# A change to a kernel

A Trainium2 kernel in Tile for eight cores. Each change is traced through the code before it is run; then its result is given, and at the end why.

## The inputs

From the reference program:

~~~python
D_MODEL = 1024
BATCH = 1
SEQ = 512
DEPTH = 2
GRID_W = 64
D_FF = 2816
N_AB = (DEPTH + 1) // 2
N_C = DEPTH // 2
D_POOL = D_MODEL // 2
POOL_WINDOWS = (2, 4, 8, 16)
N_POOL_GROUPS = len(POOL_WINDOWS)
POOL_GROUP = D_POOL // N_POOL_GROUPS
D_SSM = D_MODEL - D_POOL
SSM_GROUP = 16
N_SSM_GROUPS = D_SSM // SSM_GROUP
SSM_STATE = 64
N_HEADS = 16
HEAD_DIM = D_MODEL // N_HEADS
D_ATTN = N_HEADS * HEAD_DIM
MAX_KH = 8
KW = 16
RMS_EPS = 1e-6
DT_MIN = 1e-3
DT_MAX = 1e-1
A_RE_MAX = -1e-4
kernel_name = 'hybrid_pool_s5_natten_macaron'
F32 = jnp.float32
_first_inputs = setup_float32
_narrow_inputs = setup_float32
~~~

The reference program's inputs, by name, type and shape, before any split over the cores:

~~~text
x: bfloat16 [1, 512, 1024]
norm_g: bfloat16 [2, 6, 1024]
ffn_w_gate: bfloat16 [2, 2, 1024, 2816]
ffn_w_up: bfloat16 [2, 2, 1024, 2816]
ffn_w_down: bfloat16 [2, 2, 2816, 1024]
ab_w_in: bfloat16 [1, 1024, 1024]
pool_w: bfloat16 [1, 4, 128, 128]
pool_scale: bfloat16 [1, 512]
ssm_A_re: bfloat16 [1, 2, 32, 64]
ssm_A_im: bfloat16 [1, 2, 32, 64]
ssm_log_dt: bfloat16 [1, 2, 32]
ssm_B_re: bfloat16 [1, 2, 32, 64, 16]
ssm_B_im: bfloat16 [1, 2, 32, 64, 16]
ssm_C_re: bfloat16 [1, 2, 32, 16, 64]
ssm_C_im: bfloat16 [1, 2, 32, 16, 64]
ssm_D: bfloat16 [1, 512]
ssm_w_glu: bfloat16 [1, 512, 512]
ssm_b_glu: bfloat16 [1, 512]
ab_w_out: bfloat16 [1, 1024, 1024]
na_w_qkv: bfloat16 [1, 1024, 3072]
na_rpb: bfloat16 [1, 16, 15, 31]
na_w_out: bfloat16 [1, 1024, 1024]
~~~

## The kernel

This version passes the check below. Parts that the changes do not touch are left out, as marked.

~~~python
import math
import ml_dtypes
import numpy as np
import concourse.bass as bass
from concourse import mybir
BF = mybir.dt.bfloat16
F32 = mybir.dt.float32
I32 = mybir.dt.int32
ALU = mybir.AluOpType
ACTF = mybir.ActivationFunctionType
AX = mybir.AxisListType
RG = [list(range(8))]
EPS = 1e-6
D = 1024
FF = 352
KT = [(0, 128), (128, 128), (256, 96)]
BLOCKS = [(0, [0, 1]), (1, [0, 1, 2]), (2, [1, 2, 3]), (3, [2, 3])]
TWO_PI_HI = 6.28125
TWO_PI_LO = 2.0 * math.pi - 6.28125
_8 = ("core_a", "core_b", "hbm")
def input_shard_spec():
    return {
# ... lines 23 to 38 left out
def _consts():
# ... lines 40 to 42 left out
    for b, ws in BLOCKS:
        for w in ws:
            m = np.zeros((8, 16, 8, 16), np.float32)
            for c_ in range(16):
                c = 16 * b + c_
                cs = min(max(c - 8, 0), 48)
                for k_ in range(16):
                    kc = 16 * w + k_
                    if not (cs <= kc < cs + 16):
                        m[:, c_, :, k_] = -1e30
            masks.append(m.reshape(128, 128)[::-1])
# ... lines 54 to 68 left out
def kernel(tc, ins, outs):
    nc = tc.nc
    V, S, G, T = nc.vector, nc.scalar, nc.gpsimd, nc.tensor
# ... lines 72 to 77 left out
    with ExitStack() as es:
        W = es.enter_context(tc.sbuf_pool(name="wts", bufs=1))
        P1 = es.enter_context(tc.sbuf_pool(name="per", bufs=1))
        WK = es.enter_context(tc.sbuf_pool(name="wk", bufs=2))
        PS = es.enter_context(tc.psum_pool(name="ps", bufs=1))
        def ps_gu(dt=F32, shape=None):
            return PS.tile(shape or [128, 512], dt, name="gu", tag="gu", bufs=3)
        def ps_dn(dt=F32, shape=None):
            return PS.tile(shape or [128, 512], dt, name="dn", tag="dn", bufs=3)
        def ps_mx(dt=F32, shape=None):
            return PS.tile(shape or [128, 512], dt, name="mx", tag="mx", bufs=2)
        def warm(n, w=512, ps=None):
            b = ps or ps_dn()
            for i in range(n):
                T.matmul(b[:, 0:w], ones[:], busy[:, 0:w], start=True, stop=True)
        dma = nc.sync.dma_start
        flow, gate = [], [None]
        SYNC = mybir.DependencyInfo(mybir.DependencyClass.Sync, mybir.DependencyReason.DATA)
        def bulk(**kw):
            d = nc.sync.dma_start(**kw)
            if gate[0]:
                tc.add_manual_dep(d.ins, gate[0].ins.name, SYNC, reason="load pacing")
                gate[0] = None
            if len(flow) >= 2:
                tc.add_manual_dep(d.ins, flow[-2].ins.name, SYNC, reason="load pacing")
            flow.append(d)
# ... lines 104 to 106 left out
        xa = P1.tile([64, 1024], BF, name="xa", tag="s_G1")
        dma(out=xa[:], in_=ins["x"][0])
        sm = P1.tile([128, 320], BF, name="sm")
        nc.scalar.dma_start(out=sm[:], in_=small_d[:])
        ident, rev, iota = sm[:, 0:128], sm[:, 128:256], sm[:, 256:320]
        gn = P1.tile([96, 128], BF, name="gn")
        dma(out=gn[:], in_=ins["norm_g"][:].rearrange("l i (k p) -> (l i k) p", p=128))
        ones = P1.tile([128, 128], BF, name="ones")
        V.memset(ones[:], 1.0)
        busy = P1.tile([128, 512], BF, name="busy")
        G.memset(busy[:], 1.0)
        half = P1.tile([128, 64], BF, name="half")
        V.memset(half[:], 0.5)
        ecst = P1.tile([128, 32], F32, name="ecst")
        V.memset(ecst[:], D * EPS)
        ebc = P1.tile([1, 2, 32], BF, name="ebc")
        EB = [ebc, ebc]
        def eps_bf(e, o):
            G.tensor_copy(o[:, 0], e)
            G.tensor_tensor(o[:, 1], e, o[:, 0], ALU.subtract)
        eps_bf(ecst[0:1], ebc)
        mhalf = P1.tile([128, 1], F32, name="mhalf")
        G.memset(mhalf[:], -0.5)
        pr = P1.tile([32, 128], BF, name="pr")
        V.memset(pr[:], 0.0)
        zz = P1.tile([2, 512], BF, name="zz")
        V.memset(zz[:], 0.0)
        ldt_b = P1.tile([128, 8], BF, name="ldt_b")
        def load_rows():
            for j, nm in ((0, "ssm_A_re"), (8, "ssm_A_im")):
                for hh in range(2):
                    nc.sync.dma_start(out=pr[j:j + 8, 64 * hh:64 * hh + 64], in_=ins[nm][0].rearrange("d g p -> (d g) p"))
            nc.sync.dma_start(out=ldt_b[:], in_=ins["ssm_log_dt"][0].rearrange("d g -> (d g)").partition_broadcast(128))
        wg, wu, wd = [], [], []
        def load_ffn(n, dma=bulk, dma2=None):
            l, i = n // 2, n % 2
            g = W.tile([128, 8, FF], BF, name=f"wg{n}", tag=f"wg{n % 3}")
            u = W.tile([128, 8, FF], BF, name=f"wu{n}", tag=f"wu{n % 3}")
            d = W.tile([128, 3, D], BF, name=f"wd{n}", tag=f"wd{n % 3}")
            gs = ins["ffn_w_gate"][l, i].rearrange("(k p) f -> p k f", p=128)
            us = ins["ffn_w_up"][l, i].rearrange("(k p) f -> p k f", p=128)
            def chunk(k0, k1, dma2=None):
                dma(out=g[:, k0:k1], in_=gs[:, k0:k1])
                (dma2 or dma)(out=u[:, k0:k1], in_=us[:, k0:k1])
            def down(after=None):
                ds_ = ins["ffn_w_down"][l, i]
                xs = [dma(out=d[:, k], in_=ds_[k * 128:k * 128 + 128]) for k in range(2)]
                xs.append(dma(out=d[0:96, 2], in_=ds_[256:352]))
                for x in xs if after else ():
                    tc.add_manual_dep(x.ins, after.ins.name, SYNC, reason="load pacing")
            for k in range(0, 4 if dma2 else 8, 2):
                chunk(k, k + 2, dma2)
            def rest(after):
                x = nc.sync.dma_start(out=g[:, 4:8], in_=gs[:, 4:8])
                tc.add_manual_dep(x.ins, after.ins.name, SYNC, reason="load pacing")
                dma(out=u[:, 4:8], in_=us[:, 4:8])
# ... lines 163 to 169 left out
        bst = P1.tile([128, 8, 16], BF, name="bst")
        cn1 = P1.tile([128, 128], BF, name="cn1")
        pr2 = P1.tile([32, 128], BF, name="pr2")
        V.memset(pr2[:], 0.0)
        brow = P1.tile([128, 512], BF, name="brow")
        wip = W.tile([128, 8, 128], BF, name="wip")
        wz = W.tile([128, 8, 128], BF, name="wz")
        wgr = W.tile([128, 64], BF, name="wgr")
        band = W.tile([128, 4, 512], BF, name="band")
# ... lines 179 to 192 left out
        def load_mix0():
            wgl = W.tile([128, 8, 512], BF, name="wgl")
            for r0 in (0, 4):
                bulk(out=wgl[64:128, r0:r0 + 4], in_=ins["ssm_w_glu"][0][r0 * 64:r0 * 64 + 256].rearrange("(r p) n -> p r n", p=64))
            wo0 = W.tile([128, 8, D], BF, name="wo0")
            for r0 in range(0, 8, 2):
                for hh in range(2):
                    o = 512 * hh + r0 * 64
                    bulk(out=wo0[64 * hh:64 * hh + 64, r0:r0 + 2], in_=ins["ab_w_out"][0][o:o + 128].rearrange("(r p) n -> p r n", p=64))
            ld.update(wgl=wgl, wo0=wo0)
        def load_rpb():
            scr = nc.dram_tensor("rpb_scr", [2, 512], BF)
            dma(out=scr[:], in_=zz[:])
            dma(out=scr[:, 16:481], in_=ins["na_rpb"][0].rearrange("h a b -> h (a b)"))
            Tt = [P1.tile([128, 8, 48], BF, name=f"a_T{hh}") for hh in range(2)]
            for hh in range(2):
                base = scr[:]
                for r in range(8):
                    src = bass.AP(base.tensor, base.offset + hh * 512 + r * 31, [[1, 16], [31, 8], [1, 48]])
                    dma(out=Tt[hh][16 * r:16 * r + 16], in_=src)
            ld.update(Tt=Tt)
        def load_mask():
            mask = W.tile([128, 1280], BF, name="mask", tag="wip")
            bulk(out=mask[:], in_=mask_d[:])
            ld.update(mask=mask)
        def load_attn():
            wqkv = W.tile([128, 8, 3, 128], BF, name="wqkv", tag="wgl")
            for j in range(3):
                bulk(out=wqkv[:, :, j], in_=ins["na_w_qkv"][0][:, bass.ds(pid * 128 + 1024 * j, 128)].rearrange("(k p) f -> p k f", p=128))
            ld.update(wqkv=wqkv)
        def load_wo1():
            wo1 = W.tile([128, 8, D], BF, name="wo1")
            for r0 in range(0, 8):
                bulk(out=wo1[:, r0], in_=ins["na_w_out"][0][r0 * 128:r0 * 128 + 128])
            ld.update(wo1=wo1)
        gT = P1.tile([128, 96], F32, name="gT")
        gG = P1.tile([128, 88], F32, name="gG")
        h, AG_, RV, E2, HG = [None] * 2, [None] * 2, [None] * 2, [None] * 2, [None] * 2
        def gb(l, i, src=None):
            c0 = (l * 6 + i) * 8
            return (src or gT)[:, c0:c0 + 8].unsqueeze(2).to_broadcast([128, 8, 32])
        def wk(shape, dt, nm, bufs=2):
            return WK.tile(shape, dt, name=nm, tag=nm, bufs=bufs)
        def bro(y):
            return y[:].unsqueeze(1).to_broadcast([128, 8, 32])
# ... lines 238 to 250 left out
        def sumsq(sq, ss, e=None):
            if e is not None:
                for j in range(2):
                    T.matmul(ss, ones[0:1], e[0:1, j], start=(j == 0), stop=False)
            for k in range(8):
                T.matmul(ss, ones[:], sq[:, k, :], start=(k == 0 and e is None), stop=(k == 7))
            return ss
        def gather(a, src):
            out = WK.tile([128, 8, 8, 32], BF, name="ag", tag=f"ag{a}", bufs=1)
            o3 = out[:].rearrange("p r k t -> p r (k t)")
            with tc.collective(replica_groups=RG, shared_outs=[o3], sems=1, stream=("g", a)) as cc:
                (sem,) = cc.sems
                inc = cc.remote_dma_broadcast_einops(o3, src[:].rearrange("p k t -> p (k t)"), remote_sem=sem, repeat="R p f -> S p R f")
                cc.wait_inc(sem, inc, acquire=[o3])
            AG_[a] = out
            last_trigger[0] = cc.last_trigger
        def gather_r(a, src):
            out = WK.tile([128, 8, 32], F32, name="rv", tag=f"rv{a}", bufs=1)
            with tc.collective(replica_groups=RG, shared_outs=[out[:]], sems=1, stream=("r", a)) as cc:
                (sem,) = cc.sems
                inc = cc.remote_dma_broadcast_einops(out[:], src, remote_sem=sem, repeat="R p f -> S p R f")
                cc.wait_inc(sem, inc, acquire=[out[:]])
            RV[a] = out
            last_r[0] = cc.last_trigger
        def all_to_all(send, out, stream):
            with tc.collective(replica_groups=RG, shared_outs=[out], sems=1, stream=stream) as cc:
                (sem,) = cc.sems
                inc = cc.remote_dma_broadcast_einops(out, send, remote_sem=sem, rearrange="R p S f -> S p R f")
                cc.wait_inc(sem, inc, acquire=[out])
            last_trigger[0] = cc.last_trigger
        class Chain:
            fast = False
            def __init__(self, a, l, i, nl=None, ni=None, bank=None):
                self.bank = bank
                self.a, self.l, self.i, self.nl, self.ni = a, l, i, nl, ni
                self.e = ecst
                self.f = []
                self.sq = wk([128, 8, 32], BF, "sq", 3)
                self.tG = wk([128, 8, 32], F32, "tG")
                self.tB = wk([128, 8, 32], F32, "tB")
            def take(self, f, k0=0, k1=8):
                ks = slice(k0, k1)
                S.activation(self.sq[:, ks], f, ACTF.Square)
                self.f.append((ks, f))
                if self.ni is not None:
                    V.tensor_tensor(self.tB[:, ks], f, gb(self.l, self.i, gG)[:, ks], ALU.mult)
            def one(self):
                self.sum()
                self.one_a1()
                self.one_a2()
                self.one_b()
            def sum(self):
                eb = None
                if self.fast:
                    eb = EB[self.a] if self.e is not ecst else ebc
                self.ss = sumsq(self.sq, self.bank[:, 256:288], eb)
            def one_a1(self):
                x = self.ss
                if not self.fast:
                    x = wk([128, 32], F32, "xx", 4)
                    V.tensor_tensor(x[:], self.ss, self.e[:], ALU.add)
                self.r = bro(rsq(x))
            def one_a2(self):
                a, r = self.a, self.r
                V.tensor_tensor(self.tB[:], self.tB[:], r, ALU.mult)
                hg = WK.tile([128, 8, 32], BF, name="hn", tag=f"hn{a}", bufs=2)
                self.hg = V.tensor_tensor(hg[:], HG[a][:], self.tB[:], ALU.add)
                gather(a, hg)
            def one_b1(self):
                a = self.a
                for ks, f in self.f:
                    V.tensor_tensor(self.tG[:, ks], f, gb(self.l, self.i)[:, ks], ALU.mult)
                V.tensor_tensor(self.tG[:], self.tG[:], self.r, ALU.mult)
                V.tensor_tensor(h[a][:], h[a][:], self.tG[:], ALU.add)
            def one_b(self):
                self.one_b1()
                self.square()
            def square(self):
                self.sq2 = wk([128, 8, 32], BF, "sq", 3)
                S.activation(self.sq2[:], h[self.a][:], ACTF.Square)
            def two(self):
                a = self.a
                ss = sumsq(self.sq2, self.bank[:, 288:320], ebc if self.fast else None)
                if not self.fast:
                    x = wk([128, 32], F32, "xx", 4)
                    V.tensor_scalar(x[:], ss, D * EPS, None, ALU.add)
                    ss = x[:]
                gather_r(a, rsq(ss)[:])
                E2[a] = wk([128, 32], F32, f"e2{a}")
                V.tensor_scalar(E2[a][:], ss, 144.0 * EPS, None, ALU.mult)
                EB[a] = wk([1, 2, 32], BF, f"eb{a}")
                eps_bf(E2[a][0:1], EB[a])
                n = self.nl * 6 + self.ni + 2
                if n < 12:
                    HG[a] = WK.tile([128, 8, 32], F32, name="hgf", tag=f"hgf{a}", bufs=1)
                    V.tensor_tensor(HG[a][:], h[a][:], gb(0, n), ALU.mult)
        def two64(sq2, ss, n):
# ... lines 348 to 353 left out
            for a in range(2):
# ... lines 355 to 358 left out
                if n < 12:
                    HG[a] = WK.tile([128, 8, 32], F32, name="hgf", tag=f"hgf{a}", bufs=1)
                    V.tensor_tensor(HG[a][:], h[a][:], gb(0, n), ALU.mult)
        class Ffn:
            def __init__(self, n, a):
                self.n, self.a = n, a
                self.act = WK.tile([128, 3, 256], BF, name="act", tag=f"act{a}", bufs=1)
                self.rec = []
                self.ag = AG_[a]
            def gu_k_outer(self):
                gs = [ps_gu() for _ in KT]
                for ks in (range(0, 4), range(4, 8)):
                    order = [(k, kt) for k in ks for kt in range(3)]
                    if ks[0]:
                        order = [(k, kt) for kt in range(3) for k in ks]
                    for k, kt in order:
                        f0, fn = KT[kt]
                        for j, w in enumerate((wg[self.n], wu[self.n])):
                            T.matmul(gs[kt][0:fn, j * 256:(j + 1) * 256], w[:, k, f0:f0 + fn], self.ag[:, :, k, :], start=(k == 0 and j == 0), stop=(k == 7 and j == 1))
                for kt in range(3):
                    self.glu(kt, gs[kt])
            def gu(self, kt):
                g = self.gu_mm(kt, 0)
                self.gu_mm(kt, 1, g)
                self.glu(kt, g)
            def gu_mm(self, kt, j, gu=None):
                n, ag = self.n, self.ag
                f0, fn = KT[kt]
                gu = gu or ps_gu()
                w = (wg[n], wu[n])[j]
                for k in range(8):
                    T.matmul(gu[0:fn, j * 256:(j + 1) * 256], w[:, k, f0:f0 + fn], ag[:, :, k, :], start=(k == 0), stop=(k == 7))
                return gu
            def glu(self, kt, gu):
                self.glu_a(kt, gu)
                self.glu_b(kt, gu)
            def glu_a(self, kt, gu):
                f0, fn = KT[kt]
                gr = wk([128, 256], BF, "gr", 2)
                V.tensor_tensor(gr[0:fn], gu[0:fn, 0:256], RV[self.a][0:fn].rearrange("p r t -> p (r t)"), ALU.mult)
                self.sg = wk([128, 256], BF, "sg", 2)
                S.activation(self.sg[0:fn], gr[0:fn], ACTF.Silu)
            def glu_b(self, kt, gu):
                f0, fn = KT[kt]
                V.tensor_tensor(self.act[0:fn, kt], self.sg[0:fn], gu[0:fn, 256:512], ALU.mult)
            def dn_mm(self, bank, q, kts):
                for kt in kts:
                    f0, fn = KT[kt]
                    for e in range(2):
                        dt = 2 * q + e
                        T.matmul(bank[:, e * 256:(e + 1) * 256], wd[self.n][0:fn, kt, dt * 128:(dt + 1) * 128], self.act[0:fn, kt], start=(kt == 0 and e == 0), stop=(kt == 2 and e == 1))
            def dn_out(self, bank, q):
                p, o = q // 2, 2 * (q % 2)
                if o == 0:
                    self.send = WK.tile([128, 8, 4, 32], BF, name="send", tag=f"send{p}", bufs=1)
                src = bank[:].rearrange("p (e s t) -> p e s t", e=2, s=8)
                dst = self.send[:, :, o:o + 2, :].rearrange("p s e t -> p e s t")
                self.sent = S.activation(dst, src, ACTF.Copy)
                if o:
                    rec = WK.tile([128, 8, 128], BF, name="rec", tag=f"rec{self.a}{p}", bufs=1)
                    all_to_all(self.send[:].rearrange("p s k t -> p s (k t)"), rec[:], ("a", self.a, p))
                    self.rec.append(rec)
            def dn(self, mid=lambda: None):
                bs = [ps_dn() for _ in range(3)]
                for q in range(3):
                    self.dn_mm(bs[q], q, (0, 1))
                for q in range(3):
                    self.dn_mm(bs[q], q, (2,))
                    self.dn_out(bs[q], q)
                mid()
                b3 = ps_dn()
                self.dn_mm(b3, 3, (0, 1, 2))
                self.dn_out(b3, 3)
            def chain(self, l, i, nl=None, ni=None):
                self.c = Chain(self.a, l, i, nl, ni)
                self.c.e = E2[self.a]
                return self.c
# ... lines 436 to 450 left out
        def ssm_pre():
            prp = ps_mx(BF, [128, 32])
            T.transpose(prp[:], pr[:], ident[0:32, 0:32])
            prT = P1.tile([128, 32], F32, name="prT")
            V.tensor_copy(prT[:], prp[:])
            are_b, aim_b = prT[:, 0:8], prT[:, 8:16]
            iof = P1.tile([128, 64], F32, name="iof")
            V.tensor_copy(iof[:], iota)
            yield
            def t8(nm):
                return P1.tile([128, 8], F32, name=nm)
            def TT(*args):
                G.tensor_tensor(*args)
            def TS(*args):
                G.tensor_scalar(*args)
            dt_, ar, th, are = t8("s_dt"), t8("s_ar"), t8("s_th"), t8("s_are")
            S.activation(dt_[:], ldt_b[:], ACTF.Exp)
            mk = P1.tile([128, 9, 8], F32, name="s_mk")
            ak = P1.tile([128, 2, 72], F32, name="s_ak")
# ... lines 470 to 475 left out
            def wrap(x, shape, parts, TT=TT, TS=TS):
                n = P1.tile(shape, I32, name="wn", tag="wn%d" % shape[-1])
                m = P1.tile(shape, F32, name="wm", tag="r2" if shape[-1] == 512 else "wm%d" % shape[-1])
                TS(n[:], x, 1.0 / (2 * math.pi), None, ALU.mult)
                for c in parts:
                    TS(m[:], n[:], c, None, ALU.mult)
                    TT(x, x, m[:], ALU.subtract)
# ... lines 483 to 488 left out
            IN = 0.99999
            def sincos(t, TS=TS):
                S.activation(t[:, 1], t[:, 0], ACTF.Sin, scale=0.5)
                S.activation(t[:, 1], t[:, 1], ACTF.Square)
                S.activation(t[:, 0], t[:, 0], ACTF.Sin, scale=IN)
                TS(t[:, 1], t[:, 1], -2.0, 1.0, ALU.mult, ALU.add)
# ... lines 495 to 500 left out
            d0 = P1.tile([128, 8, 64], F32, name="s_d0")
            S.activation(d0[:], mk[:, 8].unsqueeze(2).to_broadcast([128, 8, 64]), ACTF.Copy)
            G.memset(d0[:, :, 0:1], 0.0)
            sel1 = P1.tile([128, 4, 240], BF, name="sel1")
            sel2 = P1.tile([128, 8, 176], BF, name="sel2")
            yield
            tab = P1.tile([128, 2, 512], F32, name="s_tab")
# ... lines 508 to 510 left out
            L = P1.tile([128, 2, 9, 8], F32, name="s_L")
# ... lines 512 to 523 left out
            bsw = P1.tile([128, 8, 16], BF, name="bsw")
            S.activation(bsw[0:64], bst[64:128], ACTF.Copy, scale=-1.0)
            S.activation(bsw[64:128], bst[0:64], ACTF.Copy)
            bb1 = P1.tile([128, 8, 16], F32, name="s_bb1")
            bb2 = P1.tile([128, 8, 16], F32, name="s_bb2")
            tt = P1.tile([128, 8, 16], F32, name="s_tt")
# ... lines 530 to 537 left out
            Ca = P1.tile([128, 8, 16], BF, name="s_Ca")
            Cb = P1.tile([128, 8, 16], BF, name="s_Cb")
            sh = [128, 4, 8, 16]
            u1 = WK.tile(sh, F32, name="u1", tag="u1", bufs=1)
            u2 = P1.tile(sh, F32, name="u2", tag="u2")
            def lam(x, lo, reverse, gs):
                v = x[:, lo:lo + 8, gs]
                if reverse:
                    v = v[:, ::-1]
                return v.rearrange("p k g -> p g k").unsqueeze(3).to_broadcast(sh)
            def bc(x, gs):
                return x[:, gs].unsqueeze(2).to_broadcast(sh)
            brev, bm1, bm2 = [], [], []
            for d in range(2):
                gs = slice(4 * d, 4 * d + 4)
                B = P1.tile([128, 4, 15, 16], BF, name=f"s_Br{d}")
# ... lines 554 to 566 left out
            T.matmul(cps[64:128, 1, :], cn1[:, 0:64], ident, start=True, stop=True)
            V.tensor_copy(Ca[0:64], cps[0:64, 0].rearrange("p (g h) -> p g h", h=16))
            V.tensor_scalar(Ca[64:128], cps[64:128, 0].rearrange("p (g h) -> p g h", h=16), -1.0, None, ALU.mult)
            V.tensor_scalar(Cb[:], cps[:, 1].rearrange("p (g h) -> p g h", h=16), -1.0, None, ALU.mult)
            G1 = P1.tile([128, 8, 8, 16], BF, name="s_G1")
            G2 = P1.tile([128, 8, 8, 16], BF, name="s_G2")
            v1 = P1.tile(sh, F32, name="v1", tag="r1")
            v2 = P1.tile(sh, F32, name="v2", tag="r2")
            def g_one(E, out, A_, B_, op, d, t1, t2):
                gs = slice(4 * d, 4 * d + 4)
                E.tensor_tensor(t1[:], bc(A_, gs), lam(Lre, 1, d == 1, gs), ALU.mult)
                E.tensor_tensor(t2[:], bc(B_, gs), lam(Lim, 1, d == 1, gs), ALU.mult)
                E.tensor_tensor(out[:, gs], t1[:], t2[:], op)
            g1f = lambda d: g_one(G, G1, Ca, Cb, ALU.add, d, u1, u2)
            g2f = lambda E, d: g_one(E, G2, Cb, Ca, ALU.subtract, d, *((u1, u2) if E is G else (v1, v2)))
            tcat.update(g1f=g1f, g2f=g2f, sel1=sel1)
            yield
            tpw = ps_mx(BF, [128, 8, 128])
            for k in range(8):
                T.transpose(tpw[:, k, :], wip[:, k, :], ident)
            wipT = P1.tile([128, 8, 128], BF, name="wipT", tag="r1")
            S.activation(wipT[:], tpw[:], ACTF.Copy)
            yield
            wps = ps_mx()
            for k in range(8):
                T.matmul(wps[:, k * 64:(k + 1) * 64], wipT[:, k, :], wgr[:], start=True, stop=True)
            S.activation(wz[:, :, 0:64], wps[:].rearrange("p (k d) -> p k d", k=8), ACTF.Copy)
            prp = ps_mx(BF, [128, 32])
            T.transpose(prp[:], pr2[:], ident[0:32, 0:32])
            prU = P1.tile([128, 32], F32, name="prU")
            V.tensor_copy(prU[:], prp[:])
            drf, psf = prU[:, 4:8], prU[0:64, 8:9]
            yield
            tps = []
            for d, B in enumerate(brev):
                j0 = 0 if d == 0 else 7
                tp = ps_gu(BF, [128, 4, 128])
                for g in range(4):
                    T.transpose(tp[:, g, :], B[:, g, j0:j0 + 8].rearrange("p k h -> p (k h)"), ident)
                tps.append(tp)
            M = P1.tile([128, 4, 128], BF, name="s_M")
            mp = ps_gu(F32, [128, 4, 128])
            for g in range(4):
                for t in range(8):
                    for d in range(2):
                        T.matmul(mp[:, g, t * 16:(t + 1) * 16], brev[d][:, g, 7 - t:15 - t].rearrange("p k h -> p (k h)"), Ca[:, 4 * d + g, :], start=(d == 0), stop=(d == 1))
            for d, tp in enumerate(tps):
                b1 = P1.tile([128, 4, 128], BF, name=f"s_bm1{d}")
                b2 = P1.tile([128, 4, 128], BF, name=f"s_bm2{d}")
                S.activation(b1[:], tp[:], ACTF.Copy)
                S.activation(b2[:, :, 0:64], tp[:, :, 64:128], ACTF.Copy)
                S.activation(b2[:, :, 64:128], tp[:, :, 0:64], ACTF.Copy, scale=-1.0)
                bm1.append(b1), bm2.append(b2)
            yield
            for g in range(4):
                V.scalar_tensor_tensor(M[:, g], ident, drf[:, g:g + 1], mp[:, g], ALU.mult, ALU.add)
            sincos(tab, V.tensor_scalar)
            tcat.update(sel1=sel1, sel2=sel2, psf=psf, tab=tab, d0=d0, bm1=bm1, bm2=bm2, G1=G1, G2=G2, M=M)
            yield
        zt = P1.tile([128, 8, 2, 32], BF, name="zt")
        zmark = [None]
        def zproj(a):
            zp = ps_dn()
            for k in range(8):
                T.matmul(zp[:, 0:256], wz[:, k, :], AG_[a][:, :, k, :], start=(k == 0), stop=(k == 7))
            zmark[0] = V.tensor_tensor(zt[:, :, a, :], zp[:, 0:256].rearrange("p (r t) -> p r t", r=8), RV[a][:], ALU.mult)
        us = P1.tile([128, 4, 64], BF, name="us", tag="us")
        def up_half(a):
            up = ps_dn()
            zc = zt[:, :, a, :].rearrange("p r (c t) -> p t r c", t=8)
            for g in range(4):
                for t in range(8):
                    T.matmul(up[:, g * 32:(g + 1) * 32], tcat["sel1"][:, g, 112 - 16 * t:240 - 16 * t], zc[:, t], start=(t == 0), stop=(t == 7))
            V.tensor_copy(us[:].rearrange("p g (r a c) -> p g r a c", r=8, a=2)[:, :, :, a], up[:, 0:128].rearrange("p (g r c) -> p g r c", g=4, r=8))
        def mixer0():
            c = tcat
            zf = zt[:].rearrange("p r a t -> p (r a t)")
            up_half(1)
            xps = []
            for d in range(2):
                xp, xs = ps_gu(), ps_dn()
                for g in range(4):
                    col = slice(g * 64, (g + 1) * 64)
                    rhs = us[:, g, :] if d == 0 else us[:, g, ::-1]
                    T.matmul(xp[:, col], c["bm1"][d][:, g, :], rhs, start=True, stop=True)
                    T.matmul(xs[:, col], c["bm2"][d][:, g, :], rhs, start=True, stop=True)
                xps.append((xp, xs))
            tq = ps_mx(BF, [128, 4, 128])
            for j in range(4):
                T.transpose(tq[:, j, :], zf[:, j * 128:(j + 1) * 128], ident)
            qT = P1.tile([128, 4, 128], BF, name="qT")
            S.activation(qT[:], tq[:], ACTF.Copy)
            yp = ps_gu()
            for g in range(4):
                T.matmul(yp[:, g * 64:g * 64 + 64], c["M"][:, g, :], us[:, g, :], start=(g == 0), stop=False)
            pp = ps_mx()
            for j in range(4):
                T.matmul(pp[:], qT[:, j, :], band[:, j, :], start=(j == 0), stop=(j == 3))
            yg = P1.tile([128, 512], BF, name="yg")
            S.activation(yg[0:64], pp[0:64], ACTF.Copy, scale=c["psf"])
            warm(1)
            r1 = P1.tile([128, 512], F32, name="r1", tag="r1")
            r2 = P1.tile([128, 512], F32, name="r2", tag="r2")
            p1 = P1.tile([128, 8, 64], BF, name="p1", tag="p1")
            p2 = P1.tile([128, 8, 64], BF, name="p2", tag="p2")
            for d in range(2):
                xp, xs = xps[d]
                if d:
                    warm(6)
                co = slice(256 * d, 256 * d + 256)
                gd = slice(4 * d, 4 * d + 4)
                ctab, stab = c["tab"][:, 1, co], c["tab"][:, 0, co]
                V.tensor_tensor(r1[:, co], xp[:, 0:256], ctab, ALU.mult)
                V.tensor_tensor(r2[:, co], xs[:, 0:256], stab, ALU.mult)
                V.tensor_tensor(r1[:, co], r1[:, co], r2[:, co], ALU.add)
                V.tensor_tensor_scan(r2[:, co], c["d0"][:, gd].rearrange("p g c -> p (g c)"), r1[:, co], 0.0, ALU.mult, ALU.add)
                E = G if d == 0 else V
                E.tensor_tensor(p2[:, gd].rearrange("p g c -> p (g c)"), r2[:, co], stab, ALU.mult)
                V.tensor_tensor(p1[:, gd].rearrange("p g c -> p (g c)"), r2[:, co], ctab, ALU.mult)
                for g in range(4):
                    o = g * 64
                    for G_, p_ in ((c["G1"], p1), (c["G2"], p2)):
                        w_ = G_[:, 4 * d + g].rearrange("p t h -> p (t h)")
                        last = d == 1 and g == 3 and p_ is p2
                        if d == 0:
                            T.matmul(yp[:, o + 1:o + 64], w_, p_[:, g, 0:63], start=False, stop=last)
                        else:
                            T.matmul(yp[:, o:o + 63], w_, p_[:, 4 + g, 0:63][:, ::-1], start=False, stop=last)
            ye = P1.tile([128, 4, 64], BF, name="ye")
            S.activation(ye[:].rearrange("p g c -> p (g c)"), yp[:, 0:256], ACTF.Gelu_apprx_tanh)
            yv = yg[64:128].rearrange("p (c t) -> p t c", t=8)
            for e in range(2):
                yt = ps_gu()
                for t in range(4):
                    for g in range(4):
                        T.matmul(yt[:, t * 64:(t + 1) * 64], c["sel2"][:, 4 * e + t, 48 - 16 * g:176 - 16 * g], ye[:, g, :], start=(g == 0), stop=(g == 3))
                src = yt[64:128, 0:256].rearrange("p (t c) -> p t c", t=4)
                if e == 0:
                    S.activation(yv[:, 0:4], src, ACTF.Copy, scale=0.5)
                else:
                    V.tensor_scalar(yv[:, 4:8], src, 0.5, None, ALU.mult)
            yr = P1.tile([128, 8, 64], BF, name="yr")
            all_to_all(yg[:].rearrange("p (s t) -> p s t", s=8), yr[:], "m")
            warm(10)
            gl = ps_mx()
            for m in range(4):
                T.matmul(gl[:, m * 64:(m + 1) * 64], brow[64:65, m * 128:(m + 1) * 128], half[64:65], start=True, stop=False)
                for r in range(8):
                    T.matmul(gl[:, m * 64:(m + 1) * 64], ld["wgl"][64:128, r, m * 128:(m + 1) * 128], yr[64:128, r, :], start=False, stop=(r == 7))
            warm(3)
            tg = P1.tile([128, 4, 2, 64], BF, name="tg", tag="tg")
            yh = [P1.tile([128, 8, 32], BF, name=f"yh{a}", tag=("zt", "qT")[a]) for a in range(2)]
            for a in range(2):
                S.activation(yh[a][0:64], yr[0:64, :, 32 * a:32 * a + 32], ACTF.Copy)
            glv = gl[:, 0:256].rearrange("p (m a t) -> p m a t", m=4, a=2)
            yv = yr[64:128].rearrange("p (m e) (a t) -> p m e a t", e=2, a=2)
            for a in range(2):
                for e in range(2):
                    S.activation(tg[64:128, :, e, 32 * a:32 * a + 32], glv[64 * e:64 * e + 64, :, a], ACTF.Tanh)
                for e in range(2):
                    V.scalar_tensor_tensor(yh[a][64:128].rearrange("p (m e) t -> p m e t", e=2)[:, :, e], tg[64:128, :, e, 32 * a:32 * a + 32], 1.0, yv[:, :, e, a], ALU.add, ALU.mult)
            return yh
        def post_mixer(w, src, l):
            mps = [ps_mx() for _ in range(2)]
            cs = []
            for a in range(2):
                cs.append(Chain(a, l, 3, l, 4, (ps_gu, ps_dn)[a]()))
            def proj(a, d0, d1):
                for dt in range(d0, d1):
                    for r in range(8):
                        T.matmul(mps[a][:, dt * 32:(dt + 1) * 32], w[:, r, dt * 128:(dt + 1) * 128], src(r, a), start=(r == 0), stop=(r == 7))
            cs[0].fast = cs[1].fast = True
            fb = ps_gu()
            f1 = mps[1][:, 0:256].rearrange("p (k t) -> p k t", t=32)
            proj(0, 0, 8)
            cs[0].take(mps[0][:, 0:256].rearrange("p (k t) -> p k t", t=32))
            if l == 0:
                proj(1, 0, 1)
            else:
                warm(1, 512, fb)
            cs[0].sum()
            cs[0].one_a1()
            cs[0].one_a2()
            cs[0].one_b1()
            if l == 0:
                proj(1, 1, 8)
                cs[1].take(f1)
                cs[0].square()
                table(ACTF.Silu)
                warm(5, 512, fb)
            else:
                warm(4, 512, fb)
                proj(1, 0, 8)
                cs[1].take(f1)
                cs[0].square()
                warm(2, 512, fb)
            cs[1].sum()
            cs[0].two()
            cs[1].one_a1()
            cs[1].one_a2()
            cs[1].one_b()
            cs[0].fast = cs[1].fast = False
            return cs
        acat = {}
        acat["tm"] = []
        def attn_mask(hh):
            m = P1.tile([128, 10, 8, 16], BF, name=f"a_m{hh}", tag="s_tab" if hh == 0 else "wn512")
            nb = 0
            for b, ws in BLOCKS:
                n = len(ws)
                lo = 16 * (ws[0] - b + 1)
                G.tensor_tensor(m[:, nb:nb + n], ld["Tt"][hh][:, :, lo:lo + 16 * n].rearrange("p i (w k) -> p w i k", k=16),
                                ld["mask"][:, nb * 128:(nb + n) * 128].rearrange("p (w i k) -> p w i k", w=n, i=8), ALU.add)
                nb += n
            acat["tm"].append(m)
        def attn_zero():
            qz = [P1.tile([128, 4, 8, 16], BF, name=f"a_q{i}", tag=f"s_bm1{i}") for i in range(2)]
            vz = [P1.tile([128, 4, 128], BF, name=f"a_v{i}", tag=f"s_bm2{i}") for i in range(2)]
            for t in qz + vz:
                G.memset(t[:], 0.0)
            acat.update(qz=qz, vz=vz)
        kT = P1.tile([128, 2, 4, 8, 16], BF, name="a_k", tag="zt2")
        def qkv_mm(a):
            ag = AG_[a]
            qk = ps_gu()
            for j in range(2):
                for k in range(8):
                    T.matmul(qk[:, j * 256:(j + 1) * 256], ld["wqkv"][:, k, j], ag[:, :, k, :], start=(k == 0), stop=(k == 7))
            vp = ps_gu()
            for k in range(8):
                T.matmul(vp[:, 0:256], ld["wqkv"][:, k, 2], ag[:, :, k, :], start=(k == 0), stop=(k == 7))
            return qk, vp
        def qkv(a, mm=None):
            qz, vz = acat["qz"], acat["vz"]
            ag = AG_[a]
            rv = RV[a][:].rearrange("p r (w c) -> p w r c", w=2)
            qk, vp = mm or qkv_mm(a)
            v4 = qk[:].rearrange("p (j r w c) -> p j w r c", j=2, r=8, w=2)
            for w in range(2):
                zmark[0] = V.tensor_tensor(kT[:, :, 2 * a + w], v4[:, :, w], rv[:, w].unsqueeze(1).to_broadcast([128, 2, 8, 16]), ALU.mult)
            vt = wk([128, 2, 8, 16], BF, "a_vt")
            V.tensor_tensor(vt[:].rearrange("p w r c -> p r w c"), vp[:, 0:256].rearrange("p (r w c) -> p r w c", r=8, w=2), RV[a][:].rearrange("p r (w c) -> p r w c", w=2), ALU.mult)
            for hh in range(2):
                hs = slice(64 * hh, 64 * hh + 64)
                S.activation(qz[hh][hs, 2 * a:2 * a + 2], kT[hs, 0, 2 * a:2 * a + 2], ACTF.Copy, scale=0.125)
            vq = ps_mx(BF, [128, 2, 128])
            for w in range(2):
                T.transpose(vq[:, w, :], vt[:, w].rearrange("p r c -> p (r c)"), ident)
            for hh in range(2):
                hs = slice(64 * hh, 64 * hh + 64)
                S.activation(vz[hh][:, 2 * a:2 * a + 2, hs], vq[:, :, hs], ACTF.Copy)
        def attention():
            qz, vz, tm = acat["qz"], acat["vz"], acat["tm"]
            os_ = [P1.tile([128, 8, 32], BF, name=f"a_os{a}", tag=("yg", "zt")[a]) for a in range(2)]
            orv = [P1.tile([128, 8, 32], BF, name=f"a_or{a}", tag=("yr", "qT")[a]) for a in range(2)]
            items, nb = [], 0
            for b, ws in BLOCKS:
                items += [(b, ws, nb, hh) for hh in range(2)]
                nb += len(ws)
            st = [{} for _ in items]
            ops = {}
            def score(i):
                b, ws, nb, hh = items[i]
                n = len(ws)
                sp = ps_gu()
                T.matmul(sp[:, 0:n * 128], rev, tm[hh][:, nb:nb + n].rearrange("p w i k -> p (w i k)"), start=True, stop=False)
                T.matmul(sp[:, 0:n * 128], qz[hh][:, b].rearrange("p r c -> p (r c)"), kT[:, 1, ws[0]:ws[0] + n].rearrange("p w r c -> p (w r c)"), start=False, stop=True)
                mx = wk([128, 1], F32, "a_mx", 3)
                V.tensor_reduce(mx[:], sp[:, 0:n * 128], AX.X, ALU.max, negate=True)
                st[i].update(sp=sp, mx=mx)
            def expo(i):
                n = len(items[i][1])
                pe = wk([128, 384], BF, "a_p", 3)
                sm_ = wk([128, 1], F32, "a_s", 3)
                S.activation(pe[:, 0:n * 128], st[i]["sp"][:, 0:n * 128], ACTF.Exp, bias=st[i]["mx"][:], accum_out=sm_[:])
                st[i].update(pe=pe, sm=sm_)
            def diag(i):
                V.reciprocal(st[i]["sm"][:], st[i]["sm"][:])
                st[i]["dg"] = wk([128, 128], BF, "a_d", 3)
                V.tensor_scalar(st[i]["dg"][:], ident, st[i]["sm"][:], None, ALU.mult)
            def flip(i):
                n = len(items[i][1])
                tp = ps_dn()
                for j in range(n):
                    T.matmul(tp[:, j * 128:(j + 1) * 128], st[i]["pe"][:, j * 128:(j + 1) * 128], st[i]["dg"][:], start=True, stop=True)
                pt = wk([128, 384], BF, "a_pt", 3)
                S.activation(pt[:, 0:n * 128], tp[:, 0:n * 128], ACTF.Copy)
                st[i]["pt"] = pt
            def value(i):
                b, ws, nb, hh = items[i]
                n = len(ws)
                if hh == 0:
                    ops[b] = ps_mx() if b else ps_dn()
                op = ops[b]
                for j in range(n):
                    T.matmul(op[:, 0:128], vz[hh][:, ws[j], :], st[i]["pt"][:, j * 128:(j + 1) * 128], start=(hh == 0 and j == 0), stop=(hh == 1 and j == n - 1))
                if hh == 1:
                    a, o = b // 2, 16 * (b % 2)
                    V.tensor_copy(os_[a][:, :, o:o + 16], op[:, 0:128].rearrange("p (r c) -> p r c", c=16))
                    if o:
                        all_to_all(os_[a][:], orv[a][:], ("m", "n")[a])
            for i in range(2):
                score(i)
                expo(i)
            yield
            diag(0)
            diag(1)
            yield
            flip(0)
            flip(1)
            yield
            value(0)
            value(1)
            yield
            for i in range(2, len(items) + 3):
                if 4 <= i < 10:
                    diag(i - 2)
                if i < 8:
                    score(i)
                if 4 <= i < 10:
                    flip(i - 2)
                if i < 8:
                    expo(i)
                if i >= 5:
                    value(i - 3)
            acat["orv"] = orv
            yield
        def start():
            xps = ps_gu(BF, [128, 8, 64])
            for k in range(8):
                T.transpose(xps[:, k, :], xa[:, k * 128:(k + 1) * 128], ident[0:64, 0:64])
            gps = ps_mx(BF, [128, 96])
            T.transpose(gps[:], gn[:], ident[0:96, 0:96])
            V.tensor_scalar(gT[:], gps[:], 12.0, None, ALU.mult)
            warm(3)
            hg = []
            for a in range(2):
                t = WK.tile([128, 8, 32], BF, name="hn", tag=f"hn{a}", bufs=2)
                x_sent = V.tensor_tensor(t[:], xps[:, :, a * 32:(a + 1) * 32], gb(0, 0), ALU.mult)
                gather(a, t)
            ld["rest"](x_sent)
            for a in range(2):
                h[a] = P1.tile([128, 8, 32], F32, name=f"h{a}")
                V.tensor_copy(h[a][:], xps[:, :, a * 32:(a + 1) * 32])
            for l in range(2):
                for i in (1, 5):
                    c0 = (l * 6 + i) * 8
                    V.tensor_scalar(gT[:, c0:c0 + 8], gT[:, c0:c0 + 8], 0.5, None, ALU.mult)
            V.tensor_tensor(gG[:], gT[:, 0:88], gT[:, 8:96], ALU.mult)
            sq2 = P1.tile([128, 8, 64], BF, name="sq64b", tag="p2")
            for a in range(2):
                S.activation(sq2[:, :, 32 * a:32 * a + 32], h[a][:], ACTF.Square)
            warm(2)
            two64(sq2, ps_dn()[:, 64:128], 2)
            ld["down"](rlast[0])
            load_small()
            load_mix0()
            load_ffn(1)
            load_rpb()
            warm(3)
            next(sp_)
        def weave(f, kt, c):
            c.ffn.idsum()
            g = f.gu_mm(kt, 0)
            c.sum()
            f.gu_mm(kt, 1, g)
            c.one_a1()
            f.glu_a(kt, g)
            c.one_a2()
            f.glu_b(kt, g)
            c.one_b()
        def ffn_pair(n, post, pending=None, mid=lambda j: None, c2=None):
            f0 = Ffn(n, 0)
            two = lambda: None
            if n == 0:
                f0.gu_k_outer()
                next(sp_)
                table(ACTF.Silu)
                warm(8)
            elif c2:
                f0.gu(0)
                f0.gu(1)
                c2[1].two()
                f0.gu(2)
            else:
                f0.gu(0)
                weave(f0, 1, pending)
                f0.gu(2)
                two = pending.two
            f0.dn(two)
            c0 = f0.chain(*post)
            c0.ffn = f0
            mid(0)
            if n in (1, 2):
                with tc.issue_after(last_trigger[0].ins):
                    attn_mask(0) if n == 1 else attn_zero()
            f1 = Ffn(n, 1)
            f1.gu(0)
            weave(f1, 1, c0)
            mid(1)
            f1.gu(2)
            f1.dn(c0.two)
            if n == 1:
                with tc.issue_after(last_trigger[0].ins):
                    attn_mask(1)
            c1 = f1.chain(*post)
            c1.ffn = f1
            return c0, c1
        def table(fn):
            d = wk([1, 1], F32, "dum", 2)
            S.activation(d[:], ecst[0:1, 0:1], fn)
        def finish_pending(c):
            c.ffn.idsum(split=True)
            c.one()
            if c.ni is not None:
                c.two()
        ov = outs[0][0].rearrange("(r a t) d -> a t r d", r=8, a=2)
        class Last:
            def __init__(self, ffn, l, i):
                self.ffn, self.a, self.l, self.i = ffn, ffn.a, l, i
                self.e = E2[ffn.a]
            def pre(self):
                hh = h[self.a]
                self.hi = wk([128, 8, 32], BF, "sq", 3)
                self.lo = P1.tile([128, 8, 32], BF, name="hlo", tag=f"p{self.a + 1}")
                S.activation(self.hi[:], hh[:], ACTF.Copy)
                V.tensor_tensor(self.lo[:], hh[:], self.hi[:], ALU.subtract)
                e32 = wk([128, 4, 32], F32, "e32", 1)
                V.scalar_tensor_tensor(e32[:], self.e[:].unsqueeze(1).to_broadcast([128, 4, 32]), 9.0 / 64.0, ident.rearrange("p (j t) -> p j t", j=4), ALU.mult, ALU.mult)
                self.et = wk([128, 1], F32, "et", 2)
                V.tensor_reduce(self.et[:], e32[:].rearrange("p j t -> p (j t)"), AX.X, ALU.add)
            def turn_h(self):
                self.hT = P1.tile([128, 256], F32, name="hT", tag="s_tab" if self.a == 0 else "r1")
                ps = ps_mx()
                for k in range(8):
                    o = ps[32 * (k // 2):32 * (k // 2) + 32, (k % 2) * 128:(k % 2 + 1) * 128]
                    T.matmul(o, self.hi[:, k, :], ident, start=True, stop=False)
                    T.matmul(o, self.lo[:, k, :], ident, start=False, stop=True)
                S.activation(self.hT[:], ps[:, 0:256], ACTF.Copy)
            def take(self, f, k0=0, k1=8):
                ks = slice(k0, k1)
                if k0 == 0:
                    self.sq = wk([128, 8, 32], BF, "sq", 3)
                    self.tg = P1.tile([128, 8, 32], BF, name="tgl", tag="us")
                S.activation(self.sq[:, ks], f, ACTF.Square)
                V.tensor_tensor(self.tg[:, ks], f, gb(self.l, self.i)[:, ks], ALU.mult)
            def turn(self):
                ss = self.bank[:, 256:258]
                tp = ps_gu()
                for q in range(2):
                    for j in range(4):
                        for k in range(4 * q, 4 * q + 4):
                            T.matmul(ss[32 * j:32 * j + 32, q:q + 1], self.sq[:, k, :], ones[:, 0:1], start=(k == 4 * q), stop=(k == 4 * q + 3))
                    for k in range(4 * q, 4 * q + 4):
                        T.matmul(tp[32 * (k // 2):32 * (k // 2) + 32, (k % 2) * 128:(k % 2 + 1) * 128], self.tg[:, k, :], ident, start=True, stop=True)
                x = wk([128, 1], F32, "xl", 2)
                V.scalar_tensor_tensor(x[:], ss[:, 0:1], 9.0 / 64.0, self.et[:], ALU.mult, ALU.add)
                V.scalar_tensor_tensor(x[:], ss[:, 1:2], 9.0 / 64.0, x[:], ALU.mult, ALU.add)
                r = wk([128, 1], F32, "rl", 2)
                G.tensor_tensor(r[:], x[:], mhalf[:], ALU.pow)
                self.fo = WK.tile([128, 256], BF, name="fo", tag=f"u{self.a + 1}", bufs=1)
                V.scalar_tensor_tensor(self.fo[:], tp[:, 0:256], r[:], self.hT[:], ALU.mult, ALU.add)
            def send(self):
                a = self.a
                fin = W.tile([128, 8, 256], BF, name=f"fin{a}", tag=f"wo{a}")
                for ps in ([slice(0, 128)], [slice(0, 64), slice(64, 128)])[a]:
                    with tc.collective(replica_groups=RG, shared_outs=[fin[ps]], sems=1, stream=("r" if ps.start else "g", a)) as cc:
                        (sem,) = cc.sems
                        inc = cc.remote_dma_broadcast_einops(fin[ps], self.fo[ps], remote_sem=sem, repeat="R p f -> S p R f")
                        cc.wait_inc(sem, inc, acquire=[fin[ps]])
                    if a == 0:
                        self.fin = fin
                        return
                    for j in range(ps.start // 32, ps.stop // 32):
                        dma(out=ov[a][:, :, j * 256:(j + 1) * 256], in_=fin[32 * j:32 * j + 32])
        def ffn_last(n, c2):
            f0 = Ffn(n, 0)
            f0.gu(0)
            f0.gu(1)
            c2[1].two()
            f0.gu(2)
            f1 = Ffn(n, 1)
            f0.c = l0 = Last(f0, 1, 5)
            f1.c = l1 = Last(f1, 1, 5)
            l0.pre()
            l1.pre()
            def mid():
                l0.turn_h()
                l1.turn_h()
            f0.dn(mid)
            f1.gu(0)
            f1.gu(1)
            f0.idsum()
            g = f1.gu_mm(2, 0)
            l0.turn()
            f1.gu_mm(2, 1, g)
            f1.glu(2, g)
            l0.send()
            f1.dn()
            for j in range(4):
                d = dma(out=ov[0][:, :, j * 256:(j + 1) * 256], in_=l0.fin[32 * j:32 * j + 32])
                if j == 0:
                    tc.add_manual_dep(d.ins, f1.sent.ins.name, SYNC, reason="store after the exchange")
            warm(3)
            f1.idsum(split=True)
            l1.turn()
            l1.send()
        ENG = {mybir.EngineType.PE, mybir.EngineType.DVE, mybir.EngineType.Activation}
        with tc.manual_schedule(engines=ENG):
            sp_ = ssm_pre()
            start()
            next(sp_)
            table(ACTF.Silu)
            def mid0(j):
                next(sp_)
                if j == 1:
                    with tc.issue_after(last_trigger[0].ins):
                        tcat["g1f"](0)
            c0, c1 = ffn_pair(0, (0, 1, 0, 2), mid=mid0)
            with tc.issue_after(last_trigger[0].ins):
                tcat["g1f"](1)
            next(sp_)
            zproj(0)
            c1.ffn.idsum(split=True)
            c1.fast = True
            c1.one()
            up_half(0)
            with tc.issue_after(last_trigger[0].ins):
                tcat["g2f"](G, 1)
            next(sp_)
            warm(3)
            c1.two()
            with tc.issue_after(last_r[0].ins):
                tcat["g2f"](G, 0)
            next(sp_)
            table(ACTF.Gelu_apprx_tanh)
            warm(5)
            zproj(1)
            yr = mixer0()
            c2 = post_mixer(ld["wo0"], lambda r, a: yr[a][:, r, :], 0)
            gate[0] = c2[1].hg
            load_mask()
            load_ffn(2)
            load_attn()
            load_wo1()
            load_ffn(3)
            c0, c1 = ffn_pair(1, (0, 5, 1, 0), c2=c2)
            c0, c1 = ffn_pair(2, (1, 1, 1, 2), pending=c1)
            table(ACTF.Exp)
            qkv(0)
            c1.ffn.idsum(split=True)
            c1.fast = True
            c1.sum()
            c1.one_a1()
            c1.one_a2()
            at = attention()
            next(at)
            warm(9)
            c1.one_b()
            next(at)
            c1.two()
            next(at)
            mm = qkv_mm(1)
            next(at)
            qkv(1, mm)
            next(at)
            table(ACTF.Silu)
            c2 = post_mixer(ld["wo1"], lambda r, a: acat["orv"][a][:, r, :], 1)
            ffn_last(3, c2)
~~~

## The check

Each version is built for the chip and then run in the instruction-level simulator with its race detector on. The run must end, and the outputs must be finite and agree with the reference within bounds. A version can fail by a data race, a semaphore race, a deadlock, NaN or inf, wrong values, a read of memory that it has not written, or a refusal by the build. The simulator fills memory that was never written with NaN and refuses most reads of bytes that still belong to an earlier tile. Tile gives a tile its slot at its first write; tiles of one tag take their slots in the order in which the code first writes them, while other ready work may be reordered; a deadlock over slots is found when the kernel is built.

## Change 1, to the kernel above

~~~diff
--- before.py
+++ after.py
@@ -764,7 +764,6 @@
             cs[0].two()
             cs[1].one_a1()
             cs[1].one_a2()
-            cs[1].one_b()
             cs[0].fast = cs[1].fast = False
             return cs
         acat = {}
@@ -945,9 +944,10 @@
                 warm(8)
             elif c2:
                 f0.gu(0)
+                c2[1].one_b()
                 f0.gu(1)
+                f0.gu(2)
                 c2[1].two()
-                f0.gu(2)
             else:
                 f0.gu(0)
                 weave(f0, 1, pending)
@@ -1042,9 +1042,10 @@
         def ffn_last(n, c2):
             f0 = Ffn(n, 0)
             f0.gu(0)
+            c2[1].one_b()
             f0.gu(1)
+            f0.gu(2)
             c2[1].two()
-            f0.gu(2)
             f1 = Ffn(n, 1)
             f0.c = l0 = Last(f0, 1, 5)
             f1.c = l1 = Last(f1, 1, 5)
~~~

### Trace

1. Hunks in order.
 - post_mixer: drops `cs[1].one_b()`, which reads PSUM f1 (tag mx), `self.r` and gT, and writes tG, h[1] and sq2 (tag sq).
 - ffn_pair, branch `elif c2`: adds `c2[1].one_b()` after `f0.gu(0)`, and moves `f0.gu(2)` (tag gu, act0) ahead of `c2[1].two()` (bank of tag dn, rv1, e21, eb1, hgf1).
 - ffn_last: the same two moves.

2. Does every dropped call come back exactly once? post_mixer runs twice. With l=0 its result goes to `ffn_pair(1, ..., c2=c2)`, where n is 1 and the `elif c2` branch runs. With l=1 it goes to `ffn_last(3, c2)`. Each path has one `one_b` followed by one `two`. The n=0 and n=2 calls take other branches and do not change.

3. `cs[0].fast = cs[1].fast = False` now precedes `one_b`. `one_b1` and `square` never test fast. `two` does, but it already ran after the reset. No branch flips.

4. Who reads h[1] or sq2 before the new place? Between post_mixer's end and `one_b` come load traces (l=0 only), `Ffn(n, 0)` and `f0.gu(0)`. `gu_mm` reads wg, wu and `self.ag` = AG_[0]; `glu_a` reads RV[0], set by `cs[0].two()` inside post_mixer. None touches h[1]. `two` reads sq2 and h[1] after `one_b`, so both are written by then. `self.tG` is written over slices of `self.f`; there is one take with k0=0, k1=8, so all 8 columns are covered.

5. Is f1 still alive in PSUM? mps holds both mx slots, and mps[1] is now held past gu(0). The next mx requests come later in the code. In ffn_last, `turn_h` calls `ps_mx()` inside `f0.dn(mid)`, after `one_b`. In ffn_pair the printed gu and dn use only gu and dn tiles; idsum is not printed, but its first call there is in weave, after `f0.dn`. No request for mx can block ahead of the release.

6. gu slots, 3 of them: post_mixer takes cs[0].bank and fb; gu(0), gu(1), gu(2) are three more. gu(0) takes the remaining slot once its older tile is released. gu(1) and gu(2) need cs[0].bank and fb back. The bank's last reader is `rsq(ss)` in `cs[0].two()` (through xx if not fast), and fb's last use is a warm; both precede gu(0). Neither depends on the moved calls.

7. dn slots: cs[1].bank stays until `two` reads `[:, 288:320]`. `f0.dn` asks for three dn tiles, then b3, only after `two`. Moving gu(2) earlier asks for no dn tile, so the bank's release still comes first.

8. Can the in-order queues form a cycle?
 - PE: gu(0), gu(1), gu(2), then the sums of `two`.
 - DVE: glu of 0, one_b1, glu of 1 and 2, then `two`.
 - ACT: Silu 0, Square, Silu 1 and 2.
 one_b1 waits on f1 and r, both earlier. Square waits on one_b1, and PE's sums wait on Square, already ahead of Silu 1. gu(0) waits on AG_[0], RV[0] and weights; no weight load waits on one_b, since the gate is `c2[1].hg`, written in `one_a2`. Acyclic.

9. Could a core stall on a peer? RV[0] needs every peer's `cs[0].two()`, which precedes gu(0) everywhere. The gather of AG_[1] also triggers in post_mixer. gu contains no collective, so the sequence gather 1, gather_r 1, then the sends of f0 is kept, with streams and semaphores as before. `last_trigger` is the same object at attn_mask.

10. Rotating tags. sq, bufs 3: first writes run cs[0].sq, cs[1].sq, cs[0].sq2, cs[1].sq2; the fourth needs cs[0].sq, whose reader `cs[0].sum()` is done. `hi` and later chains still follow. tG has two users of two buffers. rsq's body is not printed, but the call order is unchanged: cs[0].two, cs[1].one_a1, cs[1].two, with none inside gu, so r meets no extra rotation.

11. Late consumers: `Last(f1, 1, 5)` takes `E2[1]`, and `l1.pre()` reads h[1]; both follow `two`. `Ffn(n, 1)` reads RV[1] after `two` rebinds it. The PSUM rule on a first_mm clearing a whole bank, as the Trainium skill's "PSUM — Partial Sum Buffer" states, does no harm: the 256:288 group closed before the 288:320 group opens.

12. Weighing: only order moves, with every operand unchanged. The riskiest access is the late read of f1 in mps[1]; it closes because the next printed `ps_mx()` sits in `turn_h`, behind `one_b`. The forecast is a pass, with small doubt from the unprinted bodies.

Verdict before the run: it passes the check (chance of passing: 94 in 100).

### Result

The version passed the check.

## Why change 1 passed

A near version deadlocked:

~~~text
concourse.bass_interp.DeadlockException: Deadlock detected!
Tile ag_1989 (needed by I-1990, InstRemoteDMABroadcastHostgenTriggerAnt from kernel.py::261) is waiting for a slot of tag 'ag1' of pool 'wk' (bufs=1); all of that tag's slots are held by ag_1500.
Tile dn_1622 (needed by I-1631, InstMatmult from kernel.py::409) is waiting for a slot of tag 'dn' (without tag= or offset=, a tile's tag is its name) of pool 'ps' (bufs=3); all of that tag's slots are held by dn_1271, dn_1620, dn_1621.
If the tiles on a line above must be live at the same time, raise bufs= for their tag or give some of them another tag.
[cut]
~~~

From that version to this one:

~~~diff
--- before.py
+++ after.py
@@ -948,5 +948,5 @@
                 f0.gu(1)
                 f0.gu(2)
-                two = c2[1].two
+                c2[1].two()
             else:
                 f0.gu(0)
~~~

The place that could most easily have broken is the `dn` tag, with three slots. `post_mixer` takes `cs[1].bank` from `ps_dn()`, and its last use is in `two`: the sum into `self.bank[:, 288:320]` and the reads of it. `dn` opens with `bs = [ps_dn() for _ in range(3)]`, writes all three tiles, and only then calls `mid()`.

The near version set `two = c2[1].two`, so `two` ran as that `mid`. Four `dn` tiles then had to be live. The message shows it: dn_1622 waits while dn_1271 (the bank, the only earlier `dn` tile the code still uses there), dn_1620 and dn_1621 hold the slots. The matmul I-1631 waits for a release that needs `two`, whose matmuls stand behind it in TensorE program order. The ag1 line is likely a consequence: ag_1500 is still needed by the second half's matmuls further back.

In the passing version `c2[1].two()` runs before `f0.dn(two)`, where `two` is the empty lambda. `ffn_last` likewise calls it before `f0.dn(mid)`. The deciding rule follows from the check's slot rule, the message and the order that `tc.manual_schedule` fixes: a tile takes its slot at its first write, so where an engine's order is fixed, a held tile's last reader must not be, or depend on, work written behind the write that needs its slot on that engine. The near version ended at the build, so its outputs were never compared.

On a chip. No chip run of this version is shown, and a pass in the simulator leaves that open.

The trace in hindsight. The forecast was right. Step 7 decided it: the bank stays until `two`, and the three `dn` tiles come after. Step 6 is false in "last reader is `rsq(ss)`": with fast set, `V.tensor_scalar(E2[a][:], ss, 144.0 * EPS, None, ALU.mult)` reads the same PSUM columns later; it is still inside `cs[0].two()`, so the slot conclusion holds. Step 12 is false for l=0 in "the next printed `ps_mx()` sits in `turn_h`": there it is `vq` in `qkv`. Step 12 also ranked the mx read as riskiest; the near run shows the `dn` bank was the narrow place. Steps 5 and 10 leaned on the unprinted idsum and rsq; the pass settles those doubts for this order in the simulator.

To carry over. When a call that last reads a PSUM tile is moved later past matmul groups, count the tiles of its tag that are live at once before the call's new place, and keep that count plus the held tile within `bufs`.
